# A change to a kernel

A Trainium2 kernel in raw Bass. Each change is traced through the code before it is run; then its result is given, and at the end why.

## The inputs

From the reference program:

~~~python
D_MODEL = 1024
BATCH = 1
SEQ = 512
DEPTH = 1
RET_HEADS = D_MODEL // 256
RET_QK_DIM = D_MODEL
RET_V_DIM = 2 * D_MODEL
RET_HEAD_QK = RET_QK_DIM // RET_HEADS
RET_HEAD_V = RET_V_DIM // RET_HEADS
RET_CHUNK = 128
ROPE_BASE = 10000.0
GN_EPS = 1e-5
CONV_DIM = D_MODEL
CONV_WIDTH = 31
LN_EPS = 1e-5
RMS_EPS = 1e-6
IN_SPLITS = (RET_QK_DIM, RET_QK_DIM, RET_V_DIM, RET_V_DIM, CONV_DIM, CONV_DIM, CONV_DIM, D_MODEL, D_MODEL)
IN_WIDTH = sum(IN_SPLITS)
MEM_LEN = 256
EPS = 1e-6
HEAD_DIM = 64
ATTN_WIDTH = D_MODEL // 2
ATTN_Q_HEADS = ATTN_WIDTH // HEAD_DIM
ATTN_KV_HEADS = 2
ATTN_REP = ATTN_Q_HEADS // ATTN_KV_HEADS
KV_WIDTH = ATTN_KV_HEADS * HEAD_DIM
WINDOW = 128
ATTN_BLOCK = 128
SGU_WIDTH = D_MODEL - ATTN_WIDTH
SGU_GROUP_DIM = 64
SGU_GROUPS = SGU_WIDTH // SGU_GROUP_DIM
SGU_CHUNK = 128
IN_WIDTH_2 = ATTN_WIDTH + 2 * KV_WIDTH + 2 * SGU_WIDTH
X_HEADS = 4
X_HEAD_DIM = D_MODEL // X_HEADS
N_GROUPS = 4
EXPERTS_PER_GROUP = 8
TOP_K = 2
MOE_BLOCK = 256
def setup_inputs(seed=0):
    out = dict(first_inputs(seed))
    for name, value in second_inputs(seed + 1).items():
        if name != "x":
            out[name + "_2"] = value
    return out
def setup_inputs(seed=0):
    import zlib
    import numpy as np
    out = dict(_drawn_inputs(seed))
    spreads = {}
    factors = {'conv_b': 4.25,
     'conv_ln_g': 4.19,
     'conv_ln_b': 8.0,
     'post_norm_g': 3.744,
     'q_norm_2': 2.953,
     'attn_sinks_2': 4.419,
     'sgu_norm_2': 4.14,
     'out_norm_sgu_2': 2.86,
     'norm_cross_2': 6.414,
     'norm_mem_2': 5.247,
     'cq_norm_2': 5.503,
     'ck_norm_2': 5.935,
     'norm_ffn_2': 8.0}
    for name, (base, spread) in spreads.items():
        noise = np.random.default_rng([zlib.crc32(name.encode()), seed]).standard_normal(out[name].shape)
        drawn = base * np.exp(spread * noise) if base else spread * noise
        out[name] = __import__('jax').numpy.asarray(drawn.astype(out[name].dtype))
    for name, factor in factors.items():
        out[name] = (out[name] * factor).astype(out[name].dtype)
    return out
~~~

## The kernel

This version passes the check below. Parts that the changes do not touch are left out, as marked.

~~~python
from contextlib import ExitStack
import concourse.bass as bass
import numpy as np
from concourse import mybir
P = 128
S = 512
D = 1024
MT = S // P
KT = D // P
HEADS, HQK, HV = 4, 256, 512
TAPS = 31
WIN_COLS = (1024, 1024, 2048, 2048, 1024, 1024, 1024, 1024, 1024)
# ... lines 13 to 17 left out
GROUPS, PER_GROUP = 4, 8
EXPERTS, FF = GROUPS * PER_GROUP, 512
SLOTS = 64
MAX_BLOCKS = EXPERTS + (2 * S - 1) // SLOTS + 1
# ... lines 22 to 24 left out
ARENA = 21740
# ... lines 26 to 33 left out
def const_table():
# ... lines 35 to 39 left out
    parts = [
        ("ident", np.eye(P)),
        ("before", (p[:, None] < p[None, :])),
# ... lines 43 to 56 left out
    at = 0
# ... lines 58 to 67 left out
class Stage:
    def __init__(self, base, uses):
        self.base = list(base)
        self.places = [k % len(base) for k in range(uses)] if isinstance(uses, int) else list(uses)
        self.per = [self.places.count(b) for b in range(len(base))]
    def place(self, k):
        return self.places[k]
    def before(self, k, i=0):
        b = self.places[k]
        return i * self.per[b] + (self.base[b] + self.places[:k].count(b))
def stages(n, plan):
    base, out = [0] * n, {}
    for name, uses, steps in plan:
        out[name] = st = Stage(base, uses)
        base = [b + steps * p for b, p in zip(base, st.per)]
    return out
class Chain:
# ... lines 85 to 92 left out
        self.at, self.per = self.base + self.count, per
        self.base, self.count = i * per + self.at, 0
    def leave(self, steps):
        assert self.count == self.per, (self.count, self.per)
        self.base, self.count = (self.at + self.per * steps, 0) if steps else (None, 0)
# ... lines 98 to 114 left out
BANK_PLAN = [
# ... lines 116 to 126 left out
    ("moe", 6, 1),
]
CHUNK_PLAN = [
# ... lines 130 to 132 left out
    ("xv", (1,), 1), ("xk", (0, 1), 1), ("out2", (0, 1), 1), ("xq", (0, 1), 1), ("xv_rest", (0,), 1), ("xout", (1, 0), 1), ("moe", 3, 1),
# ... lines 134 to 159 left out
ROWS = TAPS + 3 + 5 + 3
FFN_COL = TAPS + 7
LOGITS = 8 + EXPERTS
BLOCK2_COLS = 5
def build(nc, a, out):
    banks, chunks = stages(8, BANK_PLAN), stages(3, CHUNK_PLAN)
    ctx = ExitStack()
    with ctx:
        def sb(name, shape, dt=F32):
            return ctx.enter_context(nc.sbuf_tensor(name, shape, dt))
        def sem(name):
            return ctx.enter_context(nc.semaphore(name))
        ring = sb("ring", [P, 3, 4096])
# ... lines 173 to 181 left out
        def piece_parts(n):
            return parts[:, (n - 2) % 5] if (n - 2) % 5 < 4 else fifth_part
        small = sb("small", [P, 512])
        arena = sb("arena", [P, ARENA])
# ... lines 186 to 190 left out
        def carve(shape, at=None):
            n = int(np.prod(shape))
            lo = taken[0] if at is None else at
            assert lo + n <= ARENA, (lo, n)
            if at is None:
                taken[0] = lo + n
            v = arena[:, lo:lo + n]
            if len(shape) == 2:
                v = v.rearrange("p (a b) -> p a b", a=shape[0])
            if len(shape) == 3:
                v = v.rearrange("p (a b c) -> p a b c", a=shape[0], b=shape[1])
            return v
# ... lines 203 to 219 left out
        apad = carve([TAPS - 1 + S])
# ... lines 221 to 223 left out
        conv_sum, ln_rstd = carve([S], at=ARENA - S), carve([S], at=ARENA - 2 * S)
# ... lines 225 to 241 left out
        x = carve([MT, D], at=ARENA - MT * D)
# ... lines 243 to 261 left out
        sgu_w = ring[:, 2, 0:8 * P].rearrange("p (g n) -> p g n", g=8)
        sgu_wT = ring[:, 2, 8 * P:16 * P].rearrange("p (g n) -> p g n", g=8)
# ... lines 264 to 266 left out
        assert second_free + 4 * S <= ARENA - MT * D
        mem = carve([MM, D], at=0)
        memT = ring[:, 2, MM * D:MM * D + KT * MEM].rearrange("p (t n) -> p t n", t=KT)
        xv_tok = ring[:, 2, 0:MM * D].rearrange("p (m d) -> p m d", m=MM)
# ... lines 271 to 275 left out
        assert taken[0] <= ARENA - MT * D
# ... lines 277 to 284 left out
        assert taken[0] <= ARENA - MT * D
# ... lines 286 to 292 left out
        loc = carve([MT, 8])
        top_group, top = carve([MT, 8]), carve([MT, 8])
        counts_over = carve([EXPERTS, S // SLOTS - 1])
        place_e = carve([MT, EXPERTS])
        e_tmp = carve([2 * MT, EXPERTS])
        slot_oh = carve([2 * MT, SLOTS])
        block_is = carve([2 * MT, 64])
        block_oh = carve([2 * MT, 64])
        expert_free = taken[0]
        h3T = carve([KT, S], at=expert_free)
        xg = carve([D])
        t_h, hid = carve([FF]), carve([FF])
        y_blk = carve([D])
        taken[0] = expert_free + KT * S
        y_low = carve([D])
# ... lines 308 to 313 stand in the diff
        top_i = sb("top_i", [P, MT, 8], U32)
        dest_i = sb("dest_i", [P, 3, 2 * MT], I32)
        slot_tok = sb("slot_tok", [SLOTS, 64], U32)
        idx = sb("idx", [SLOTS, 1], U32)
        idx_out = sb("idx_out", [SLOTS, 1], U32)
        plan_row = sb("plan_row", [1, P], I32)
        n_steps = sb("n_steps", [1, 1], I32)
        conv_dram = nc.dram_tensor("conv_dram", [P, KT, S], F32).ap()
        gates_dram = nc.dram_tensor("gates_dram", [KT, P, 2, S], F32).ap()
        h3_rows = nc.dram_tensor("h3_rows", [S, D], F32).ap()
        ps = ctx.enter_context(nc.psum_tensor("ps", [P, 8, 512], F32))
        bank_filled = [sem(f"bank{b}_filled") for b in range(8)]
        bank_drained = [sem(f"bank{b}_drained") for b in range(8)]
        weights_landed = [sem(f"weights{s}_landed") for s in range(3)]
        weights_used = [sem(f"weights{s}_used") for s in range(3)]
        const_in, cols_in, x_in, c_in, pos_in, rows_in = (sem(n) for n in (
            "const_in", "cols_in", "x_in", "c_in", "pos_in", "rows_in"))
# ... lines 331 to 359 left out
        ffn_in, h3_stored, gate_in, gate_ready = (sem(n) for n in (
            "ffn_in", "h3_stored", "gate_in", "gate_ready"))
        h3T_even = sem("h3T_even_ready")
# ... lines 363 to 367 left out
        half_landed = [sem(f"expert_half{n}_landed") for n in range(6)]
        piece_hi = sem("piece_hi_ready")
# ... lines 370 to 374 left out
        pool_own, actT_hi, h3T_ready = sem("pool_own"), sem("actT_hi_ready"), sem("h3T_ready")
# ... lines 376 to 378 left out
        out_done = sem("out_done")
# ... lines 380 to 399 left out
        def row(v, n=None):
            return v.rearrange("(o n) -> o n", o=1)
# ... lines 402 to 407 left out
        def piece_released(eng, g):
            if g in PIECE_FILLS:
                stage, k = PIECE_FILLS[g]
                eng.wait_ge(bank_filled[banks[stage].place(k)], banks[stage].before(k) + 1)
            else:
                eng.wait_ge(piece_used[g % 4], PIECE_USES[g])
        block = ctx.enter_context(nc.Block())
        @block.sync
        def _(sp):
            def chunk(stage, j, halves, i=0):
                st = chunks[stage]
                s, n = st.place(j), st.before(j, i)
                if not (isinstance(n, int) and n == 0):
                    sp.wait_ge(weights_used[s], n)
                for dst, src in halves(ring[:, s, :]):
                    sp.dma_start(dst, src).then_inc(weights_landed[s], 16)
            def pair(r, src):
                k, n = src.shape[1], src.shape[2]
                v = r[:, 0:k * n].rearrange("p (k n) -> p k n", k=k)
                return [(v[:, 0:k // 2, :], src[:, 0:k // 2, :]), (v[:, k // 2:k, :], src[:, k // 2:k, :])]
# ... lines 428 to 466 left out
            def mix_chunk(j):
                src = (w_ret[:, 0:KT], w_ret[:, KT:], w_conv)[j // 2]
                stage, use = ("mix", j) if j < 3 else ("mix_rest", j - 3)
                chunk(stage, use, lambda r: pair(r, src[:, :, j % 2 * 512:(j % 2 + 1) * 512]))
# ... lines 471 to 498 left out
            for dst, v in ((qn_row, "q_norm_2"), (kn_row, "k_norm_2"), (sgun_row, "sgu_norm_2"), (sink_row, "attn_sinks_2")):
                sp.dma_start(dst, row(a[v]).partition_broadcast(P)).then_inc(gains_in, 16)
            sp.wait_ge(weights_used[2], chunks["moe"].before(2))
            sp.dma_start(sgu_w, a["sgu_w_2"].rearrange("g i j -> i g j")).then_inc(sguw_in, 16)
            project("xv", tiles(a["w_cv_2"])[:, :, 0:512])
            for stage, w in (("xk", "w_ck_2"), ("out2", "w_out_2")):
                project(stage, tiles(a[w]))
            sp.wait_ge(actT_ready, 7 * KT)
            for dst, v in ((cqn_row, "cq_norm_2"), (ckn_row, "ck_norm_2")):
                sp.dma_start(dst, row(a[v]).partition_broadcast(P)).then_inc(mem_in, 16)
            sp.dma_start(ffn_row, row(a["norm_ffn_2"]).partition_broadcast(P)).then_inc(ffn_in, 16)
            sp.dma_start(wr[:, :, 0:GROUPS], tiles(a["w_router_group_2"])).then_inc(ffn_in, 16)
            for g in range(GROUPS):
                lo = 8 + g * PER_GROUP
                sp.dma_start(wr[:, :, lo:lo + PER_GROUP], tiles(a["w_router_expert_2"][g])).then_inc(ffn_in, 16)
            project("xq", tiles(a["w_cq_2"]))
# ... lines 515 to 524 stand in the diff
                        else:
                            for c in range(2):
                                sp.wait_ge(piece_split[4 * j + 2 * n + c], before)
                    sp.dma_start(dst, half).then_inc(half_landed[2 * j + n], 16)
            for j in (0, 1, 2):
                if j == 2:
                    sp.wait_ge(actT_ready, 9 * KT)
                sp.wait_ge(weights_used[j], chunks["moe"].before(j))
                expert_weights(j, 0)
# ... lines 534 to 552 stand in the diff
        def _(pe):
            def landed(stage, j, i=0):
                st = chunks[stage]
                pe.wait_ge(weights_landed[st.place(j)], (st.before(j, i) + 1) * 32)
                return ring[:, st.place(j), :]
            def bank(stage, k, i=0):
                st = banks[stage]
                n = st.before(k, i)
                if not (isinstance(n, int) and n == 0):
                    pe.wait_ge(bank_drained[st.place(k)], n)
                return ps[:, st.place(k), :]
            def filled(stage, k, last):
                last.then_inc(bank_filled[banks[stage].place(k)], 1)
            def product(o, lhs, rhs):
                for k, (l, r) in enumerate(zip(lhs, rhs)):
# ... lines 568 to 577 left out
            def project(stage, srcT, mtiles, widths, rows_wait=None):
                k = 0
                for j, n in enumerate(widths):
                    r = landed(stage, j)
                    w = r[:, 0:KT * n].rearrange("p (k n) -> p k n", k=KT)
                    for m in range(mtiles):
# ... lines 584 to 586 left out
                        mm.then_inc(bank_filled[banks[stage].place(k)], 1)
# ... lines 588 to 600 left out
            def split_project(stage, widths, g, first_bank=0, ready=None, beside=None):
                k = first_bank
                for n in widths:
                    ks = 1024 // n
                    for q in range(KT // ks):
                        w = split(g).rearrange("p h (k n) -> p h k n", k=ks)
                        for m in range(MT):
                            o = bank(stage, k + m) if q == 0 else ps[:, banks[stage].place(k + m), :]
                            for c in range(ks):
                                t = q * ks + c
                                if ready is not None and k == first_bank and m == 0:
                                    pe.wait_ge(actT_ready, ready + t + 1)
                                mm = split_product(o[:, 0:n], hi_lo(actT[:, :, t, m * P:(m + 1) * P]),
                                                   hi_lo(w[:, :, c, :]), t == 0, t == KT - 1)
                            if q == KT // ks - 1:
                                filled(stage, k + m, mm)
                        piece_done(g, mm)
                        if beside is not None:
                            beside(q)
# ... lines 620 to 626 stand in the diff
                pe.transpose(o[:, t * nrow:(t + 1) * nrow], colrows[:, t * P:(t + 1) * P], ident[0:nrow, 0:nrow])
            filled("columns", 0, pe.transpose(o[:, KT * nrow:KT * nrow + 8], sgub_rows[:, :], ident[0:8, 0:8]))
            pe.wait_ge(h0_ready, MT)
            for t in range(KT):
                turn("hT", t, [h0[:, m, t * P:(t + 1) * P] for m in range(MT)])
            o = bank("mod", 0)
            for g in range(4):
                pe.wait_ge(ada_ready, g + 1)
                n = 2 if g < 3 else 1
                for c in range(4):
                    mm = product(o[:, 4 * g + c:4 * g + c + 1], [ada_sum[:, 2 * g + q, c * P:(c + 1) * P] for q in range(n)],
                                 [cst("ones")[:, 0:1]] * n)
            filled("mod", 0, mm)
            def conv_weights(n):
                return split(n).rearrange("p h (k n) -> p h k n", k=KT)
# ... lines 642 to 656 left out
            def four_tiles(outs, k0, g, ready=None):
                for q in range(4):
                    w = split(g + q).rearrange("p h (k n) -> p h k n", k=2)
                    for k in range(4):
                        o = ps[:, banks[outs].place(k0 + k), :] if q else bank(outs, k0 + k)
                        for c in range(2):
                            if ready is not None and k == 0:
# ... lines 664 to 730 left out
            def turn_rows(stage, src, n):
                pe.wait_ge(row_ready, n * MT)
                for t in range(KT):
                    turn(stage, t, [src[:, m, t * P:(t + 1) * P] for m in range(MT)])
# ... lines 735 to 808 left out
            for half, stage in enumerate(("xqT", "xqT_rest")):
                pe.wait_ge(xq_ready, 1 + half)
                for c in range(4):
                    t = 4 * half + c
                    turn(stage, c, [xq_tok[:, m, t * P:(t + 1) * P] for m in range(MT)])
                if half == 0:
# ... lines 815 to 837 left out
            def logits(t):
                pe.wait_ge(h3T_ready if t % 2 else h3T_even, t // 2 + 1)
                for m in range(MT):
                    o = ps[:, banks["route"].place(m), :] if t else bank("route", m)
# ... lines 842 to 852 left out
            product(o[:, 0:MT * EXPERTS], [cst("before"), cst("ones")],
# ... lines 854 to 862 left out
            pe.wait_ge(plan_col_ready, 1)
            filled("route", 5, pe.transpose(bank("route", 5)[0:1, 0:P], plan_col, ident))
            def turn_slots(stage, k, rows, n, i=0):
                o = bank(stage, k, i)
                pe.nop().then_inc(settled, 1)
                for q in range(n):
                    mm = pe.transpose(o[:, q * SLOTS:(q + 1) * SLOTS], rows[0:SLOTS, :].rearrange("s (p t) -> s t p", t=n)[:, q, :],
                                      ident[0:SLOTS, 0:SLOTS])
                filled(stage, k, mm)
            pe.wait_ge(plan_ready, 2)
            steps = pe.snap(pe.value_load(n_steps[0:1, 0:1], min_val=EXPERTS - 1, max_val=MAX_BLOCKS - 1))
            pe.wait_ge(xg_in, 16)
            turn_slots("moe0", 0, xg, KT)
            def up(stage, b, i=0):
                st = banks[stage]
# ... lines 878 to 885 stand in the diff
                    if n == 4:
                        o = bank(stage, 2, i)
                    pe.wait_ge(piece_split[n], b + 1)
                    w = piece_parts(n)
                    for c in range(2):
                        t = 2 * (n % 4) + c
                        half = slice(c * 512, (c + 1) * 512)
                        if n < 4:
                            mm = split_product(o[0:SLOTS, :], [xgT[:, t, h, :] for h in range(2)], [w[:, h, half] for h in range(2)],
                                               t == 0, t == KT - 1)
                        else:
                            rows = xgT[:, t].rearrange("p h s -> p (h s)")
                            pe.matmul(o, rows, w[:, 0, half], start=t == 0, stop=False)
                            mm = pe.matmul(o, rows, w[:, 1, half], start=False, stop=t == KT - 1)
                    if n % 4 == 3:
                        filled(stage, 1 + n // 4, mm)
                    else:
                        mm.then_inc(up_used, 1)
                pe.wait_ge(xg_in, (b + 2) * 16)
                turn_slots(stage, 0, xg, KT, i)
            def down(c):
                st = banks["moe"]
                ys = [bank("moe", 4 + g, c) for g in range(2)]
                pe.wait_ge(bank_drained[st.place(3)], st.before(3, c))
                for n in range(4):
                    pe.wait_ge(piece_split[8 + n], c + 1)
                    w = piece_parts(8 + n)
                    for g in range(2):
                        rows = hidT[:, n].rearrange("p h s -> p (h s)")
                        pe.matmul(ys[g], rows, w[:, 0, g * 512:(g + 1) * 512], start=n == 0, stop=False)
                        mm = pe.matmul(ys[g], rows, w[:, 1, g * 512:(g + 1) * 512], start=False, stop=n == 3)
                        if n == 3:
                            filled("moe", 4 + g, mm)
                    if n < 3:
                        mm.then_inc(down_used, 1)
            def turn_hidden(stage, b, i=0):
                pe.wait_ge(hid_ready, b + 1)
                turn_slots(stage, 3, hid, 4, i)
            up("moe_first", 0)
            pe.wait_ge(block_w_ready, 1)
# ... lines 926 to 935 stand in the diff
            own = Chain(act, act_own)
            def full(stage, k, i=0):
                st = banks[stage]
                act.wait_ge(bank_filled[st.place(k)], st.before(k, i) + 1)
                return ps[:, st.place(k), :]
            def drained(stage, k, ins):
                ins.then_inc(bank_drained[banks[stage].place(k)], 1)
            def release(stage, j):
                act.nop().then_inc(weights_used[chunks[stage].place(j)], 1)
            split_to = [0]
            def ahead(upto):
                for g in range(split_to[0], upto):
                    stage, j, k, _ = PIECE_CHUNK[g]
                    st = chunks[stage]
                    if k == 0:
                        act.wait_ge(weights_landed[st.place(j)], (st.before(j) + 1) * 32)
                    if g >= 4:
                        piece_released(act, g - 4)
                    act.copy(parts[:, g % 4, 0, :], ring[:, st.place(j), k * 1024:(k + 1) * 1024]).then_inc(dense_hi, 1)
                split_to[0] = max(upto, split_to[0])
            sets = [0]
            def roots(src, dst, eps_col, scale=1.0):
                sets[0] += 1
# ... lines 959 to 965 stand in the diff
                act.dma_start(colrows[at:at + v.shape[0], :], v).then_inc(cols_in, 16)
                at += v.shape[0]
            act.dma_start(colrows[at:at + 1, 0:512], row(a["out_norm_attn_2"])).then_inc(cols_in, 16)
            act.dma_start(colrows[at:at + 1, 512:], row(a["out_norm_sgu_2"])).then_inc(cols_in, 16)
            at += 1
            act.dma_start(colrows[at:at + 1, :], row(a["norm_ffn_2"])).then_inc(cols_in, 16)
            at += 1
            act.dma_start(colrows[at:at + 1, :], a["pre_norm_g"]).then_inc(cols_in, 16)
            for k in range(2):
                act.dma_start(colrows[at + 1 + k:at + 2 + k, :], a["b_ada"][:, k * D:(k + 1) * D]).then_inc(cols_in, 16)
            act.dma_start(sgub_rows[:, :], a["sgu_b_2"]).then_inc(cols_in, 16)
            act.wait_ge(x_in, 16)
            for m in range(MT):
                own(act.activation(h0[:, m, :], x0[:, m, :], ACT.Square, accum_out=st_ms[:, m:m + 1]))
                own.wait()
# ... lines 981 to 985 left out
            def take_T(stage, col):
                for t in range(KT):
                    o = full(stage, t)
                    kw = {} if col is None else {"scale": cols[:, t, col:col + 1]}
                    act.activation(actT[:, 0, t, :], o, ACT.Copy, **kw).then_inc(actT_hi, 1)
            def weigh(i, lo, hi):
# ... lines 992 to 995 left out
                for k in range(lo, hi):
                    j = TAPS - POOL_TAPS + k
                    act.activation(products[:, k, :], apad[:, j:j + S], ACT.Copy,
                                   scale=cols[:, i, j:j + 1]).then_inc(products_ready, 1)
            for t in range(KT):
                own(act.copy(x0T[:, t, :], full("hT", t)))
# ... lines 1002 to 1040 left out
            def high_T(srcs):
                for t, v in srcs:
                    act.copy(actT[:, 0, t, :], v).then_inc(actT_hi, 1)
# ... lines 1044 to 1050 left out
            def gated_conv():
# ... lines 1052 to 1055 left out
                for t in range(KT):
                    act.wait_ge(ln_y_ready, t + 1)
                    g, bias = cols[:, t, TAPS + 1:TAPS + 2], cols[:, t, TAPS + 2:TAPS + 3]
# ... lines 1059 to 1062 left out
            for h in range(HEADS):
                g = PIECE[f"head{h}"]
                ahead(g + 7)
                for m in range(MT):
                    own(act.copy(v_tok[:, m, :], full(f"hv{h}", m)))
# ... lines 1068 to 1089 left out
                for e in range(4):
                    own(act.copy(retT[:, h * 4 + e, :], full(f"ht{h}", e)))
# ... lines 1092 to 1097 left out
            for n in range(3):
# ... lines 1099 to 1101 left out
                for q in range(4):
                    ahead(g + 8 * n + 9 + q)
                    src = (retT[:, KT:, :], conv_backT, mergedT)[n]
                    if n == 2:
                        act.wait_ge(merged_ready, 2 * q + 2)
                    high_T([(t, src[:, t, :]) for t in (2 * q, 2 * q + 1)])
            def take(stage, k, dst, func=ACT.Copy, done=None, n=512, mtiles=None, scale=None):
# ... lines 1109 to 1111 left out
                own(act.activation(dst, o[:, 0:n], func, **({} if scale is None else {"scale": scale})))
                own.wait()
                drained(stage, k, act.nop())
                if done is not None:
                    act.nop().then_inc(done, 1)
# ... lines 1117 to 1120 left out
            def out_squares(k, dst):
                own(act.activation(squares[:, 0:512], full("out", k), ACT.Square, accum_out=dst))
# ... lines 1123 to 1143 left out
            take_T("h2T", TAPS + 3)
            x_squares(MT - 1)
            act.wait_ge(in2_r_ready, 1)
            def take_turned():
                for r in range(4):
                    take("qkT", r, qT[:, r, :], done=qkT_ready)
                take("qkT", 4, kT[:, P:], done=qkT_ready)
                for c in range(4):
                    o = full("memT", c).rearrange("p (q n) -> p q n", q=2)
                    for q in range(2):
                        own(act.activation(memT[:, 2 * c + q, :], o[:, q, :], ACT.Copy, scale=cols[:, 2 * c + q, TAPS + 5:TAPS + 6]))
# ... lines 1155 to 1159 left out
            for k in range(16):
# ... lines 1161 to 1165 left out
                dst, n = ((q_tok, 512), (kv_tok, 256), (u_tok, 512), (g_tok, 512))[j]
                take("in2", k, dst[:, m, :], ACT.Gelu_apprx_tanh if j >= 2 else ACT.Copy, done=in2_ready, n=n,
# ... lines 1168 to 1172 left out
            def memory(u):
                stage, j, m = MEMORY[u]
                half = 1 if stage == "xv_rest" else j
                dst = (xk_tok if stage == "xk" else xv_tok)[:, m, half * 512:(half + 1) * 512]
# ... lines 1177 to 1179 left out
                own(act.activation(dst, o, ACT.Copy, scale=mem_r[:, m:m + 1]))
# ... lines 1181 to 1185 left out
            for n in range(MT):
# ... lines 1187 to 1189 left out
                half = 16 * (n % 2)
                for hd in range(AH):
                    v = s_tok[n % 2][:, hd, :]
                    act.activation(v, v, ACT.Exp, bias=nmx[:, half + hd:half + hd + 1],
                                   accum_out=den[:, half + hd:half + hd + 1]).then_inc(p_ready, 1)
                sinkx = nmx[:, half + AH:half + 2 * AH]
# ... lines 1196 to 1203 left out
            take_T("mixT", TAPS + 6)
# ... lines 1205 to 1207 left out
            for c in range(4):
                take("xkT", c, xkT[:, 2 * c:2 * c + 2, :].rearrange("p q n -> p (q n)"), done=xkT_ready)
            take_T("hqT", TAPS + 4)
# ... lines 1211 to 1213 left out
            for k in range(8):
                if k % MT == 0:
                    ahead(PIECE["xq"] + 7 + k)
                take("xq", k, xq_tok[:, k % MT, (k // MT) * 512:(k // MT + 1) * 512], done=xq_in,
# ... lines 1218 to 1221 left out
            for half, stage in enumerate(("xqT", "xqT_rest")):
                for c in range(4):
                    take(stage, c, xqT[:, 4 * half + c, :], done=xqT_ready)
                if half == 0:
# ... lines 1226 to 1238 left out
            for k in range(8):
                take("xpT", k, xpT[:, k, :], done=xpT_ready)
# ... lines 1241 to 1245 left out
                own(act.activation(h3_tok[:, m, :], x[:, m, :], ACT.Square, accum_out=st_ms[:, m:m + 1]))
                own.wait()
                act.activation(st_rms[:, m:m + 1], st_ms[:, m:m + 1], ACT.Sqrt, bias=eps[:, 0:1], scale=1.0 / D).then_inc(rms_ready, 1)
            for m in range(MT - 1):
                row_root(m)
            for t in range(1, KT, 2):
                if t == 3:
                    row_root(MT - 1)
                own(act.activation(h3T[:, t, :], full("h3T", t), ACT.Copy, scale=cols[:, t, FFN_COL:FFN_COL + 1]))
                own.wait()
                drained("h3T", t, act.nop())
                act.nop().then_inc(h3T_ready, 1)
            def high(n, block, used=None, ends=None):
                act.wait_ge(half_landed[2 * (n // 4) + n % 4 // 2], (block + 1) * 16)
                if ends is not None:
# ... lines 1261 to 1267 stand in the diff
                high(n, 0)
            act.wait_ge(gate_in, 1)
            act.activation(gexp, gexp, ACT.Exp).then_inc(gate_ready, 1)
            act.wait_ge(gate_in, 2)
            act.activation(dl, dl, ACT.Exp).then_inc(gate_ready, 1)
            act.wait_ge(plan_ready, 2)
            steps = act.snap(act.value_load(n_steps[0:1, 0:1], min_val=EXPERTS - 1, max_val=MAX_BLOCKS - 1))
            def high_hidden(stage, i=0):
                o = full(stage, 3, i)
                act.copy(hidT[:, :, 0, :], o[:, 0:4 * SLOTS].rearrange("p (t n) -> p t n", t=4)).then_inc(hidT_hi, 1)
            def high_rows(stage, k, i=0):
                o = full(stage, k, i)
                act.copy(xg_rows, o[:, 0:KT // 2 * SLOTS].rearrange("p (t n) -> p t n", t=KT // 2)).then_inc(xg_rows_ready, 1)
                act.copy(xgT[:, :, 0, :], o.rearrange("p (t n) -> p t n", t=KT)).then_inc(xgT_hi, 1)
            def gate(stage, i=0):
                drained(stage, 1, act.activation(t_h[0:SLOTS, :], full(stage, 1, i)[0:SLOTS, :], ACT.Silu))
            def low_up(stage, i=0):
                act.copy(up_low[0:SLOTS, :], full(stage, 2, i)[SLOTS:2 * SLOTS, :]).then_inc(up_low_ready, 1)
            def low_rows(c):
                for g in range(2):
                    act.copy(y_low[0:SLOTS, g * 512:(g + 1) * 512],
                             full("moe", 4 + g, c)[SLOTS:2 * SLOTS, :]).then_inc(y_low_ready, 1)
# ... lines 1290 to 1295 left out
            def round(b, i):
                high(7, b, used=(up_used, b * 4 + 1))
                gate("moe", i)
# ... lines 1299 to 1301 left out
                low_up("moe", i)
                high_rows("moe", 0, i)
# ... lines 1304 to 1308 left out
            with act.Fori(0, act.snap(steps - 1)) as r:
                high(2, r + 2, ends=("moe", 2, r))
# ... lines 1311 to 1314 left out
                high_hidden("moe", r)
                round(r + 2, r + 1)
            low_rows(act.snap(steps - 1))
            high_hidden("moe", act.snap(steps - 1))
            for n in range(8, 12):
                high(n, steps)
            low_rows(steps)
        @block.vector
        def _(dve):
            own = Chain(dve, dve_own)
            def full(stage, k, i=0):
                st = banks[stage]
                dve.wait_ge(bank_filled[st.place(k)], st.before(k, i) + 1)
                return ps[:, st.place(k), :]
            def drained(stage, k, ins):
                ins.then_inc(bank_drained[banks[stage].place(k)], 1)
            def mean_squares(srcs, dst, junk, ready_n=None):
                for m, s in enumerate(srcs):
                    own(dve.tensor_tensor_reduce(out=junk, in0=s, in1=s, scale=1.0, scalar=0.0, op0=ALU.mult,
                                                 op1=ALU.add, accum_out=dst[:, m:m + 1]))
                    own.wait()
                dve.nop().then_inc(ms_ready, 1)
            def head_squares(src, groups, width, dst, junk):
                own(dve.tensor_tensor(junk, src, src, ALU.mult))
                own.wait()
                own(dve.tensor_reduce(dst, junk.rearrange("p (g d) -> p g d", d=width), AX.X, ALU.add))
# ... lines 1341 to 1347 left out
            def low_T(stage, n, col):
                for t in range(KT):
# ... lines 1350 to 1352 left out
                    if col is None:
# ... lines 1354 to 1376 left out
            for bits in (5, 13, None):
                part = float(np.float32(left)) if bits is None else float(np.floor(left * 2 ** bits) / 2 ** bits)
# ... lines 1379 to 1390 left out
            def weigh_rows(stage, j, dst):
                st = chunks[stage]
                s = st.place(j)
                dve.wait_ge(weights_landed[s], (st.before(j) + 1) * 32)
                w = ring[:, s, :].rearrange("p (k n) -> p k n", k=KT)
                for t in range(KT):
                    if t < 2:
                        own(dve.tensor_scalar(dst[:, t, :], w[:, t, :], c_col[:, t:t + 1], None, ALU.mult))
                    else:
                        own.wait(1)
                        own(dve.scalar_tensor_tensor(out=dst[:, t % 2, :], in0=w[:, t, :], scalar=c_col[:, t:t + 1],
                                                     in1=dst[:, t % 2, :], op0=ALU.mult, op1=ALU.add))
                own.wait()
                dve.nop().then_inc(weights_used[s], 1)
                if stage == "ada" and j == 3:
                    own(dve.tensor_tensor(dst[:, 0, :], dst[:, 0, :], dst[:, 1, :], ALU.add))
# ... lines 1407 to 1436 left out
            own(dve.memset(apad[:, 0:TAPS - 1], 0.0))
            own.wait()
            for i in range(KT):
# ... lines 1440 to 1444 left out
                own(dve.tensor_tensor(apad[:, TAPS - 1:], o, sig_u, ALU.mult))
# ... lines 1446 to 1449 left out
                taps = TAPS - POOL_TAPS
                for j in range(taps):
                    acc = ps[:, TAP_BANKS[j % 2], :]
                    if j == 0:
                        own(dve.tensor_scalar(acc, apad[:, 0:S], col[:, 0:1], col[:, TAPS:TAPS + 1], ALU.mult, ALU.add))
# ... lines 1455 to 1610 left out
            for k, m in enumerate(OUT_TILES):
                reciprocals(m, m + 1)
                for half, use in enumerate((m, MT + k)):
                    lo = half * 512
# ... lines 1615 to 1621 left out
            low_T("h2T", 6, TAPS + 3)
# ... lines 1623 to 1746 left out
            low_T("mixT", 7, TAPS + 6)
            own(dve.memset(wr[:, :, GROUPS:8], 0.0))
            def add_out(stage, tile_done=None):
                for k in range(8):
# ... lines 1751 to 1755 left out
                    if tile_done is not None and k >= MT:
# ... lines 1757 to 1773 left out
            low_T("hqT", 8, TAPS + 4)
# ... lines 1775 to 1779 left out
            for half in range(2):
                dve.wait_ge(xq_in, MT * (half + 1))
                lo = half * 2 * MT
                for m in range(MT):
                    for c in range(2):
                        v = xq_tok[:, m, (2 * half + c) * XD:(2 * half + c + 1) * XD]
# ... lines 1786 to 1792 left out
                for m in range(MT):
                    for c in range(2):
                        hd = 2 * half + c
# ... lines 1796 to 1821 left out
            for m in range(MT):
# ... lines 1823 to 1826 left out
                dve.nop().then_inc(h3T_even, 1)
# ... lines 1828 to 1920 left out
                own.wait()
                dve.nop().then_inc(slot_oh_ready, 1)
            own(dve.tensor_scalar(n_steps[:, :], incl[0:1, EXPERTS - 1:EXPERTS], 1.0, None, ALU.subtract))
            own(dve.tensor_scalar(e_tmp[:, 0, :], incl, cst("token")[:, 0:1], 0.0, ALU.is_le, ALU.add, accum_out=plan_col))
            own.wait()
            dve.nop().then_inc(plan_ready, 1)
            own(dve.tensor_scalar(plan_col, plan_col, cst("first_blocks"), float(EXPERTS - 1), ALU.add, ALU.min))
            own.wait()
            dve.nop().then_inc(plan_col_ready, 1)
            own(dve.tensor_scalar(slot_tok[:, :], full("route", 6)[0:SLOTS, 0:64], float(SKIPPED),
                                  cst("last_row")[0:SLOTS, :], ALU.add, ALU.min))
            own.wait()
            drained("route", 6, dve.nop())
            dve.nop().then_inc(slots_ready, 1)
            own(dve.tensor_copy(plan_row[:, :], full("route", 5)[0:1, 0:P]))
# ... lines 1936 to 1944 stand in the diff
            dve.wait_ge(gate_ready, 2)
            own(dve.tensor_reduce(gsum, gexp.rearrange("p (m g) -> p m g", g=GROUPS), AX.X, ALU.add))
            own(dve.tensor_scalar(tden, dl, 1.0, None, ALU.add))
            own.wait()
            own(dve.tensor_tensor(tden, tden, gsum, ALU.mult))
            own.wait()
            own(dve.reciprocal(w01[:, 0:MT], tden))
            own.wait()
            own(dve.tensor_tensor(w01[:, MT:], w01[:, 0:MT], dl, ALU.mult))
            own.wait()
            own(dve.tensor_tensor(block_w, block_is, spread(w01, 64), ALU.mult))
            own.wait()
            dve.nop().then_inc(block_w_ready, 1)
            steps = dve.snap(dve.value_load(n_steps[0:1, 0:1], min_val=EXPERTS - 1, max_val=MAX_BLOCKS - 1))
            moe = Chain(dve, dve_moe)
            def rest(stage, k, dst, i=0):
                o = full(stage, k, i).rearrange("p (t n) -> p t n", t=KT)
                drained(stage, k, dve.tensor_tensor(dst[:, :, 1, :], o, dst[:, :, 0, :].bitcast(F32), ALU.subtract))
# ... lines 1963 to 1966 left out
            def add_rows(c):
                dve.wait_ge(y_blk_free, c + 1)
                dve.wait_ge(y_low_ready, (c + 1) * 2)
                for g in range(2):
                    moe(dve.tensor_tensor(y_blk[0:SLOTS, g * 512:(g + 1) * 512], full("moe", 4 + g, c)[0:SLOTS, :],
                                          y_low[0:SLOTS, g * 512:(g + 1) * 512], ALU.add))
                moe.wait()
                for g in range(2):
                    drained("moe", 4 + g, dve.nop())
                dve.nop().then_inc(y_sum_ready, 1)
            def hidden(stage, b, i=0):
                dve.wait_ge(up_low_ready, b + 1)
                moe(dve.tensor_tensor(up_sum[0:SLOTS, :], full(stage, 2, i)[0:SLOTS, :], up_low[0:SLOTS, :], ALU.add))
                moe.wait()
                drained(stage, 2, dve.nop())
                st = banks[stage]
                dve.wait_ge(bank_drained[st.place(1)], st.before(1, i) + 1)
                w = slot_w[0:SLOTS, b:b + 1] if isinstance(b, int) else slot_w[0:SLOTS, bass.ds(b, 1)]
                moe(dve.scalar_tensor_tensor(out=hid[0:SLOTS, :], in0=up_sum[0:SLOTS, :], scalar=w,
                                             in1=t_h[0:SLOTS, :], op0=ALU.mult, op1=ALU.mult))
                moe.wait()
                dve.nop().then_inc(hid_ready, 1)
                dve.wait_ge(xgT_hi, b + 2)
                rest(stage, 0, xgT, i)
            dve.wait_ge(xgT_hi, 1)
            rest("moe0", 0, xgT)
            for n in (6, 7):
                low(n, n - 2)
            own(dve.tensor_copy(slot_w[0:SLOTS, :], full("route", 7)[0:SLOTS, 0:64]))
            own.wait()
# ... lines 1997 to 2005 stand in the diff
                moe.enter(r, 4)
                for n in (2, 3, 4, 5):
                    low(n, r * 10 + (14 + n))
                add_rows(r)
                low_hidden("moe", r + 1, r)
                for n in (6, 7, 8, 9, 10, 11):
                    low(n, r * 10 + (14 + n))
                hidden("moe", r + 2, r + 1)
            moe.base = steps * moe.per + (moe.at - moe.per)
            moe.count = 0
            low_hidden("moe", steps, dve.snap(steps - 1))
            add_rows(dve.snap(steps - 1))
            for n in (8, 9, 10, 11):
                low(n, steps * 10 + (n - 2))
            add_rows(steps)
        @block.gpsimd
        def _(pool):
            own = Chain(pool, pool_own)
            split_to = [0]
            def lows(upto):
                for g in range(split_to[0], upto):
# ... lines 2027 to 2029 left out
                    pool.tensor_tensor(parts[:, g % 4, 1, :], ring[:, st.place(j), k * 1024:(k + 1) * 1024],
                                       parts[:, g % 4, 0, :].bitcast(F32), ALU.subtract).then_inc(dense_split, 1)
                    if last:
                        pool.wait_ge(dense_split, g + 1)
                        pool.nop().then_inc(weights_used[st.place(j)], 1)
# ... lines 2035 to 2055 left out
            pool.wait_ge(h3_stored, 16)
            pool.wait_ge(plan_ready, 1)
            steps = pool.snap(pool.value_load(n_steps[0:1, 0:1], min_val=EXPERTS - 1, max_val=MAX_BLOCKS - 1))
# ... lines 2059 to 2075 left out
            def turned(stage, i=0):
                st = banks[stage]
                pool.wait_ge(bank_filled[st.place(0)], st.before(0, i))
# ... lines 2079 to 2081 left out
            turned("moe", 0)
            gather(2)
            pool.wait_ge(out_done, 16)
            pool.nop().then_inc(y_blk_free, 1)
            with pool.Fori(0, pool.snap(steps - 1)) as r:
                turned("moe", r + 1)
# ... lines 2088 to 2090 left out
            add_to_out(pool.snap(steps - 1))
            added(pool.snap(steps - 1))
            add_to_out(steps)
_INS = ["x", "c", "positions", "w_ada", "b_ada", "pre_norm_g", "w_in", "conv_w", "conv_b", "conv_ln_g", "conv_ln_b",
        "w_ret_out", "w_conv_out", "w_out", "post_norm_g", "mem_2", "norm_mix_2", "w_in_2", "q_norm_2", "k_norm_2",
# ... lines 2096 to 2110 left out
~~~

## The check

Each version is built for the chip and then run in the instruction-level simulator with its race detector on. The run must end, and the outputs must be finite and agree with the reference within bounds. A version can fail by a data race, a semaphore race, a deadlock, NaN or inf, wrong values, a read of memory that it has not written, or a refusal by the build. The simulator fills memory that was never written with NaN and refuses most reads of bytes that still belong to an earlier tile. The race detector takes semaphore waits and drains, with what follows from them, as order. Queue order serves between TensorE's matmuls and transposes, except in the row-tile case below; on another engine it does not order a compute instruction's write after an earlier compute instruction's read, whatever the distance. It also counts as data races, when nothing orders them, two engines on one PSUM bank and 32-partition quadrant, reads included; two matmuls from different row tiles of one tiling mode into one bank and quadrant; and two Pool instructions in which different Q7 cores both read or both write the same 16 partitions, the cores being counted from each operand's start partition. A wait on an engine's compute instruction covers its earlier compute instructions. Most reads of SBUF or PSUM bytes last written under another tensor's name are refused, padding included.

## Change 1, to the kernel above

~~~diff
--- before.py
+++ after.py
@@ -308,6 +308,7 @@
         up_low, up_sum = carve([FF]), carve([FF])
         xg_rows = carve([KT // 2, SLOTS])
         block_w = block_oh
+        second_w = [carve([4096], at=ARENA - MT * D), carve([4096], at=0)]
         slot_w = carve([64])
         assert taken[0] <= MT * D + 10 * D + 2 * XD + D
         assert taken[0] <= ARENA - MT * D
@@ -515,10 +516,11 @@
             project("xv_rest", tiles(a["w_cv_2"])[:, :, 512:])
             project("xout", tiles(a["w_co_2"]))
             experts_w = [a[n].rearrange("e (p t) f -> e p (t f)", p=P) for n in ("w1_2", "w3_2", "w2_2")]
-            def expert_weights(j, expert, before=None):
+            def expert_weights(j, expert, before=None, place=None):
+                place = ring[:, j, :] if place is None else place
                 src = experts_w[j][bass.ds(expert, 1)].rearrange("o p n -> p (o n)")
                 for n in range(2):
-                    dst, half = ring[:, j, n * 2048:(n + 1) * 2048], src[:, n * 2048:(n + 1) * 2048]
+                    dst, half = place[:, n * 2048:(n + 1) * 2048], src[:, n * 2048:(n + 1) * 2048]
                     if before is not None:
                         if j == n == 0:
                             sp.wait_ge(w1_half_used, before)
@@ -534,19 +536,26 @@
             sp.wait_ge(row_ready, 3 * MT)
             sp.dma_start(h3_rows.rearrange("(m p) d -> p m d", p=P), h3_tok).then_inc(h3_stored, 16)
             sp.dma_start(out_v, x).then_inc(out_done, 16)
-            for j in range(2):
-                expert_weights(j, 1, 1)
+            sp.wait_ge(h3T_ready, KT)
+            sp.wait_ge(h3_stored, 16)
+            expert_weights(1, 1, place=second_w[1])
+            sp.wait_ge(out_done, 16)
+            expert_weights(0, 1, place=second_w[0])
             sp.wait_ge(plan_ready, 2)
             steps = sp.snap(sp.value_load(n_steps[0:1, 0:1], min_val=EXPERTS - 1, max_val=MAX_BLOCKS - 1))
             def planned(b):
                 return sp.snap(sp.value_load(plan_row[0:1, bass.ds(b, 1)], min_val=0, max_val=EXPERTS - 1))
-            with sp.Fori(0, sp.snap(steps - 1)) as r:
-                e, e_before = planned(r + 2), planned(r + 1)
+            for n in range(4):
+                sp.wait_ge(half_landed[n], 32)
+            for j in range(2):
+                expert_weights(j, planned(2), 1)
+            expert_weights(2, planned(1), 1)
+            with sp.Fori(0, sp.snap(steps - 2)) as r:
+                e, e_before = planned(r + 3), planned(r + 2)
                 for j in range(2):
-                    expert_weights(j, e, r + 2)
-                expert_weights(2, e_before, r + 1)
+                    expert_weights(j, e, r + 3)
+                expert_weights(2, e_before, r + 2)
             expert_weights(2, planned(steps), steps)
-            sp.wait_ge(out_done, 16)
             sp.wait_ge(y_added, steps * 16 + 16)
             sp.nop().then_inc(settled, 1)
         @block.tensor
@@ -620,7 +629,7 @@
                         g += 1
                     k += MT
             pe.wait_ge(const_in, 16)
-            pe.wait_ge(cols_in, 16 * 14)
+            pe.wait_ge(cols_in, 16 * 15)
             nrow = ROWS
             o = bank("columns", 0)
             for t in range(KT):
@@ -878,8 +887,9 @@
                 o = bank(stage, 1, i)
                 pe.wait_ge(half_landed[0], (b + 1) * 16)
                 pe.wait_ge(xg_rows_ready, b + 1)
+                w1 = second_w[0] if isinstance(b, int) and b == 1 else ring[:, 0, :]
                 for t in range(KT // 2):
-                    mm = pe.matmul(o[0:SLOTS, :], xg_rows[:, t, :], ring[:, 0, t * FF:(t + 1) * FF], start=t == 0, stop=False)
+                    mm = pe.matmul(o[0:SLOTS, :], xg_rows[:, t, :], w1[:, t * FF:(t + 1) * FF], start=t == 0, stop=False)
                 mm.then_inc(w1_half_used, 1)
                 pe.wait_ge(bank_drained[st.place(0)], st.before(0, i))
                 for n in range(2, 8):
@@ -926,10 +936,13 @@
             filled("route", 7, product(bank("route", 7)[0:SLOTS, 0:64], [slot_oh[:, q, :] for q in range(2 * MT)],
                                        [block_w[:, q, :] for q in range(2 * MT)]))
             turn_hidden("moe_first", 0)
-            with pe.Fori(0, steps) as r:
-                up("moe", r + 1, r)
-                down(r)
-                turn_hidden("moe", r + 1, r)
+            up("moe", 1, 0)
+            down(0)
+            turn_hidden("moe", 1, 0)
+            with pe.Fori(0, pe.snap(steps - 1)) as r:
+                up("moe", r + 2, r + 1)
+                down(r + 1)
+                turn_hidden("moe", r + 2, r + 1)
             down(steps)
         @block.scalar
         def _(act):
@@ -959,7 +972,7 @@
                 act.wait_ge(ms_ready, sets[0])
                 act.activation(dst, src, ACT.Sqrt, bias=eps[:, eps_col:eps_col + 1], scale=scale).then_inc(rms_ready, 1)
             act.dma_start(pos_i[:, :], a["positions"].partition_broadcast(P)).then_inc(pos_in, 16)
-            per_feature = [a["conv_w"][0], a["conv_b"], a["conv_ln_g"], a["conv_ln_b"], row(a["norm_mix_2"]),
+            per_feature = [a["conv_w"][0][0:TAPS - 1], a["conv_w"][0][TAPS - 1:TAPS], a["conv_b"], a["conv_ln_g"], a["conv_ln_b"], row(a["norm_mix_2"]),
                            row(a["norm_cross_2"]), row(a["norm_mem_2"])]
             at = 0
             for v in per_feature:
@@ -1261,7 +1274,8 @@
                     full(*ends)
                 elif used is not None:
                     act.wait_ge(*used)
-                act.copy(piece_parts(n)[:, 0, :], ring[:, n // 4, n % 4 * 1024:(n % 4 + 1) * 1024]).then_inc(piece_hi, 1)
+                src = second_w[n // 4] if isinstance(block, int) and block == 1 and n < 8 else ring[:, n // 4, :]
+                act.copy(piece_parts(n)[:, 0, :], src[:, n % 4 * 1024:(n % 4 + 1) * 1024]).then_inc(piece_hi, 1)
             for g in range(len(PIECE_CHUNK) - 4, len(PIECE_CHUNK)):
                 piece_released(act, g)
             for n in range(2, 6):
@@ -1936,9 +1950,10 @@
             own.wait()
             drained("route", 5, dve.nop())
             dve.nop().then_inc(plan_ready, 1)
-            def low(n, done):
+            def low(n, done, src=None):
+                src = ring[:, n // 4, :] if src is None else src
                 dve.wait_ge(piece_hi, done + 1)
-                dve.tensor_tensor(piece_parts(n)[:, 1, :], ring[:, n // 4, n % 4 * 1024:(n % 4 + 1) * 1024],
+                dve.tensor_tensor(piece_parts(n)[:, 1, :], src[:, n % 4 * 1024:(n % 4 + 1) * 1024],
                                   piece_parts(n)[:, 0, :].bitcast(F32), ALU.subtract).then_inc(piece_split[n], 1)
             for n in (2, 3, 4, 5):
                 low(n, n - 2)
@@ -1997,9 +2012,11 @@
             drained("route", 7, dve.nop())
             hidden("moe_first", 0)
             for n in (2, 3, 4, 5):
-                low(n, 4 + n)
+                low(n, 4 + n, second_w[n // 4])
             low_hidden("moe_first", 0)
-            for n in (6, 7, 8, 9, 10, 11):
+            for n in (6, 7):
+                low(n, 4 + n, second_w[n // 4])
+            for n in (8, 9, 10, 11):
                 low(n, 4 + n)
             hidden("moe", 1)
             with dve.Fori(0, dve.snap(steps - 1)) as r:
~~~

### Trace

1. The hunks in order.
 - Carve: `second_w[0]` is arena columns 17644 to 21740 and `second_w[1]` is columns 0 to 4096; `taken[0]` is not moved.
 - `expert_weights`: gains `place`, and the destination becomes a slice of it.
 - SP tail: block 1's w1 and w3 go to `second_w` after new waits on `h3T_ready`, `h3_stored` and `out_done`. Block 2's w1 and w3 are loaded before the loop, and the loop runs `steps - 2` trips.
 - PE: the `cols_in` count goes from 14 to 15, `up` picks `w1`, and block 1 is peeled from the loop.
 - Act: `conv_w` is split into 30 rows and 1 row, and `high` chooses its source.
 - DVE: `low` gains `src`, and block 1 passes `second_w`.

2. `cols_in`. Before the change there were 7 entries of `per_feature`, 2 output norms, `norm_ffn_2`, `pre_norm_g`, 2 of `b_ada`, and `sgub_rows`, which makes 14. Splitting `conv_w` makes 15, and the PE waits 16 * 15 = 240. The rows are 0 to 29 and then 30, so `at` still reaches 31 afterwards. This closes by count.

3. Extents. `second_w[0]` has 4096 columns and MT * D = 4096, exactly the place of `x = carve([MT, D], at=ARENA - MT * D)`. `second_w[1]` lies at column 0, and its other residents are in lines left out. `carve` with `at` given leaves `taken[0]` alone and asserts `lo + n <= ARENA`: 21740 <= 21740 holds. There is no refusal here.

4. Is `x` free when `second_w[0]` is filled? SP first waits `row_ready` 3 * MT, and then issues `sp.dma_start(out_v, x).then_inc(out_done, 16)`. It waits `out_done` 16 before the load. The Trainium skill's page on DMA says that only the full increment shows a DMA's data landed, and this wait takes the full 16. The store's read of `x` is therefore finished. Act's `Square` reads of `x` feed `rms_ready`, which comes before the rows are normalised. The printed lines show no later reader of `x`.

5. The SP program from `h3_stored` on. The first new line is `sp.wait_ge(h3T_ready, KT)`, and KT = D // P = 8. Who increments `h3T_ready`? Act's loop is `for t in range(1, KT, 2)`, ending in `act.nop().then_inc(h3T_ready, 1)`.
 - t = 1 gives 1.
 - t = 3 gives 2.
 - t = 5 gives 3.
 - t = 7, the last, gives 4.

6. Does DVE supply the other four? Its loop `for m in range(MT)` holds `dve.nop().then_inc(h3T_even, 1)`, so the even tiles count on a different semaphore, declared as `h3T_even = sem("h3T_even_ready")`. The consumer agrees: `pe.wait_ge(h3T_ready if t % 2 else h3T_even, t // 2 + 1)` waits `h3T_ready` at 1, 2, 3, 4 for t = 1, 3, 5, 7 and `h3T_even` at 1 to 4 for t = 0, 2, 4, 6. Each semaphore is built to end at MT = 4.

7. Could a left-out line raise `h3T_ready` further? Lines 1823 to 1826 and 1828 to 1920 are not printed. An early extra increment from another engine would let the PE's wait for an odd tile be met by the wrong increment, and the kernel before the change passes. A later increment of 4 has no printed purpose, since no printed wait before the change asks for more than 4. The printed lines put the final value at 4. The wait for 8 is therefore never met.

8. What follows. SP stops before `expert_weights(1, 1, place=second_w[1])`, so `half_landed[2]` and `half_landed[3]` stay at 16 from block 0, and `half_landed[0]` stays at 16 too. In `up("moe", 1, 0)` the PE meets `pe.wait_ge(half_landed[0], (b + 1) * 16)` with b = 1, a wait for 32. Act's `high(n, 1)` waits `half_landed[2 * (n // 4) + n % 4 // 2]` at 32 as well. PE, Act, then DVE through `piece_hi`, and Pool through `bank_filled` all stop. SP waits for no one who could still raise `h3T_ready`. This is a hang on every schedule.

9. The remaining ring order. Block 2's w1 and w3 go to ring slots 0 and 1 with `before` = 1, that is, after block 0's reads. Block 1 no longer uses those slots, so this is right. Trip r = 0 loads block 3 with `before` = 3. `w1_half_used` and `piece_split` reach 3 only once block 2 is used. The same trip loads w2 of block 2 with `before` = 2, after block 1. A middle trip r = 10 loads block 13 with 13 and w2 of block 12 with 12. The last trip r = steps - 3 loads block `steps` with `steps` and w2 of block `steps - 1`. `expert_weights(2, planned(steps), steps)` then completes w2. `steps` is at least 31, so `steps - 2` is positive.

10. Do two DMAs in flight share a half semaphore? Before block 2's loads, `for n in range(4): sp.wait_ge(half_landed[n], 32)` holds them until block 1's halves have fully landed. That wait closes the mixing of increments for this pair.

11. The consumers' choice of source. `up` takes `second_w[0]` only for the Python integer 1. The peeled PE call passes b = 1, and its loop starts at `r + 2`. `high` does the same for n < 8. DVE passes `second_w[n // 4]` for n = 2 to 7 and the ring for 8 to 11. These agree with SP's placement. The peeled `down(0)` and `turn_hidden("moe", 1, 0)` keep the old trip 0 arguments, and the loop continues with i = `r + 1`. The counts stay consistent.

12. Whether arena columns 0 to 4096 still hold something live cannot be settled from the printed lines. That question is not reached, since the hang comes before the first write there.

13. Weighing. The certain fault is SP's wait for 8 on a semaphore that Act raises four times. An overlap at column 0 would be only possible, and no instruction writes there under the new code before the wait. The forecast is a deadlock at `sp.wait_ge(h3T_ready, KT)`. The remaining doubt is an increment in the lines left out.

Verdict before the run: it deadlocks (chance of passing: 6 in 100).

### Result

The version deadlocked.

~~~text
DeadlockException: Deadlock detected!
simulate(): machine quiescent with 9 timeline(s) still parked — deadlock:
  The program has branches, so an instruction said to be still to come may never run.
  Core 0: SP is stuck at I-299 (EventSemaphore, just before kernel.py:530): h3T_ready (Sem247) is 4 and must be >= 8. Everything found on this core that adds to it has run; ACT I-7968 (EventSemaphore, just before kernel.py:1278) is the last in program order.
  Core 0: PL is stuck at I-11647 (FusedRegOps, just before kernel.py:2078): bank0_filled (Sem100) is 53 and must be >= 54. PE I-6192 (Matmult, kernel.py:878) would add 1, but comes 43 instructions after I-6141, where PE is stuck; 1 more instruction would add to it.
  Core 0: ACT is stuck at I-8011 (EventSemaphore, just before kernel.py:1278): expert_half1_landed (Sem217) is 16 and must be >= 32. SP I-304 (DMACopy, kernel.py:530) would add 16, but comes 4 instructions after I-299, where SP is stuck; 2 more instructions would add to it.
  Core 0: PE is stuck at I-6141 (EventSemaphore, just before kernel.py:892): expert_half0_landed (Sem216) is 16 and must be >= 32. SP I-303 (DMACopy, kernel.py:530) would add 16, but comes 3 instructions after I-299, where SP is stuck; 2 more instructions would add to it.
  Core 0: DVE is stuck at I-10664 (TensorTens
~~~

## Trying a fix

Steps 5 to 8 found it: SP at I-299 needs `h3T_ready` at 8, but Act's odd tiles end it at 4. Line 530 therefore never issues the loads PE and Act await. A repair can count the even tiles on `h3T_even`; no other new wait printed mixes the two.

~~~diff
--- before.py
+++ after.py
@@ -537,5 +537,6 @@
             sp.dma_start(h3_rows.rearrange("(m p) d -> p m d", p=P), h3_tok).then_inc(h3_stored, 16)
             sp.dma_start(out_v, x).then_inc(out_done, 16)
-            sp.wait_ge(h3T_ready, KT)
+            sp.wait_ge(h3T_ready, KT // 2)
+            sp.wait_ge(h3T_even, KT // 2)
             sp.wait_ge(h3_stored, 16)
             expert_weights(1, 1, place=second_w[1])
~~~

Each semaphore receives KT // 2 = 4 increments, so both waits can end, and together they cover all eight h3T tiles before `second_w[1]` is filled. SP now reaches block 1's loads, and the half counts reach 32 for PE and Act. The risk is what the hang hid: another reader or writer of arena columns 0 to 4096, or the reordered loads. The loop counts agree in the printed lines, so a pass is more likely than not. Chance of passing: 77 in 100.

The patched version passed the check.

The pass confirms that SP's waits can now end and that the loads behind them run without a race or a hang in the simulator; the patched version was not run on a chip. It cures the fault: the wait for all eight tiles stays, split over the two semaphores that count them, and no part of the change is given up. No run left the `h3T_even` wait out, so it is not shown that a repair must count the even tiles there.

## Why change 1 failed

A threshold above the sum of all increments of a semaphore is never met; the rule comes from the code's counts and the run. Before the change SP had no wait on `h3T_ready` here: block 1's w1 and w3 were loaded into the ring by `expert_weights(j, 1, 1)`, so the wrong count is new. The Trainium skill's page on debugging hangs lists an unsatisfiable set of semaphore waits as a cause of hangs, so a chip would hang too (not run).

The trace in hindsight. The forecast was right. Steps 5 and 6 decided it by counting four increments on each of the two semaphores; step 8 followed the stall to PE and Act as the message shows. Step 3 is false where it puts all the other residents of `second_w[1]`'s place in left-out lines: the printed `mem = carve([MM, D], at=0)` starts at the same column 0. Steps 12 and 13, where they say that nothing writes there before the wait, hold only for the new loads, since `mem` is one of the earlier tenants. None of these slips touches the forecast. Step 7 rested on left-out lines, and the message settles its doubt: nothing found is left to add to the count. Step 12 left open what lives in arena columns 0 to 4096; the patched version still loads `second_w[1]` there and passes, which closes the doubt for the checker only.

To carry over. When a change adds a wait on an existing semaphore, count every increment of it over its loops; where tiles split between two engines count on two semaphores, the total number of tiles is the wrong threshold for either.
